# Two-layer RMS-normed trunk: retention and pooling, banded attention, squared-ReLU MLPs

A Trainium2 kernel in raw Bass, and a series of changes to it. Each change is traced through the code, then its result is given.

The residual stream lives in `X` as eight tiles of 128 by 1024, and the projections run as units of matmuls on the tensor engine, each into one half of `PU`, with operands split into high and low parts. The sync queue streams the weights into `raw`, ACT and DVE split them, and GpSimd loads tables, spills and reloads `X`, builds the attention bias and stores the output. Layer 0 mixes by retention heads and causal pooling windows, layer 1 by banded attention in pairs, and each is followed by a squared-ReLU MLP in `FB` blocks. Each engine runs its own instruction stream, and counting semaphores such as `unit_done`, `unit_read`, `w_lo`, `a_ready` and `r_ready` order writers and readers across them. `PM` is shared in turn by the norm sums, the value transposes, the retention scores, the pooling products and the group norm.

## The inputs

The reference program's inputs, by name, type and shape:

~~~text
x: float32 [1, 1024, 1024]
mix_norm: float32 [2, 1024]
ffn_norm: float32 [2, 1024]
w_ffn_in: float32 [2, 1024, 4096]
w_ffn_out: float32 [2, 4096, 1024]
ab_w_in: float32 [1, 1024, 2560]
ab_gn_gain: float32 [1, 512]
ab_w_pool: float32 [1, 4, 128, 128]
ab_pool_scale: float32 [1, 512]
ab_w_out: float32 [1, 1024, 1024]
c_w_qkv: float32 [1, 1024, 3072]
c_rel_bias: float32 [1, 16, 257]
c_w_out: float32 [1, 1024, 1024]
final_norm: float32 [1024]
~~~

## The kernel

This version passes the check below. Parts that the changes do not touch are left out, as marked.

~~~python
from contextlib import ExitStack
import concourse.bass as bass
from concourse import mybir
P = 128
D = 1024
S = 1024
KT = D // P
HALF = 512
FB = 4
RET_HEADS = 4
POOL_WINDOWS = (2, 4, 8, 16)
POOL_GROUPS = len(POOL_WINDOWS)
EDGE = POOL_WINDOWS[-1]
ATT_GROUPS = 8
DH = 64
QT = S // P
BAND = 640
REL = 256
REL_ROW = 383
RMS_EPS = 1e-6
GN_EPS = 1e-5
MASKED = -1e30
N_OUT0 = 4 * RET_HEADS + POOL_GROUPS
N_MLP0 = N_OUT0 + KT
N_ATT = N_MLP0 + 2 * KT * FB
N_OUT1 = N_ATT + 3 * ATT_GROUPS
N_MLP1 = N_OUT1 + KT
N_UNITS = N_MLP1 + 2 * KT * FB
def head_pair(h):
    return 0 if isinstance(h, int) and h == 0 else 2 * h + POOL_GROUPS // 2
def head_tile(h):
    return 0 if isinstance(h, int) and h == 0 else h + POOL_GROUPS
EARLY = 3
def squares(v, m):
    return KT * v + m + 1 - EARLY
RET_STEPS = [(max(HALF * half, P * j), HALF * (half + 1) - max(HALF * half, P * j), j)
             for half in (0, 1) for j in range(4 * (half + 1))]
N_RET = len(RET_STEPS)
C_ID = 0
C_GAIN = C_ID + P
C_GN = C_GAIN + 5 * KT
C_PS = C_GN + RET_HEADS
C_CNT = C_PS + POOL_GROUPS
C_ALL = C_CNT + POOL_GROUPS * EDGE
F32 = mybir.dt.float32
F32R = mybir.dt.float32r
ALU = mybir.AluOpType
ACT = mybir.ActivationFunctionType
class Chain:
    def __init__(self, eng, sem):
        self.eng, self.sem, self.base, self.k = eng, sem, 0, 0
    def link(self, ins):
        ins.then_inc(self.sem, 1)
        self.k += 1
        self.eng.wait_ge(self.sem, self.base + self.k)
    def enter(self, i, per):
        outer = (self.base, self.k)
        self.base, self.k = self.base + self.k + i * per, 0
        return outer
    def leave(self, outer, per, count):
        assert self.k == per, (self.k, per)
        self.base, self.k = outer[0], outer[1] + per * count
def trunk_kernel(nc, weights, x_in, small, rot, decay, w_pool, rel, out, spill):
    with ExitStack() as ctx:
        def sb(name, shape, dt=F32):
            return ctx.enter_context(nc.sbuf_tensor(name, shape, dt))
        def sem(name):
            return ctx.enter_context(nc.semaphore(name))
        def next_place():
            return (nc.sbuf_base + 31) // 32 * 32
        x_at = next_place()
        X = sb("X", [P, KT, S])
# ... lines 73 to 80 left out
        R = sb("R", [P, S])
        t_at = next_place()
        T = sb("T", [P, 4, S])
        C = sb("C", [P, C_ALL])
# ... lines 85 to 88 left out
        WP = sb("WP", [P, POOL_GROUPS * P])
        PU = ctx.enter_context(nc.psum_tensor("PU", [P, 4, HALF], F32))
        PM = ctx.enter_context(nc.psum_tensor("PM", [P, 4, HALF], F32))
# ... lines 92 to 94 left out
        OT = X[:, 2, :]
# ... lines 96 to 102 left out
        def alias(name, shape, dt, offset):
            return nc.alloc_sbuf_tensor_at(name, shape, dt, offset=offset)
# ... lines 105 to 107 left out
        VV = alias("VV", [P, QT, 2 * P], F32R, x_at + 4 * S * 5)
        PT = alias("PT", [P, 2, 2, BAND], F32R, t_at + 4 * 2 * BAND)
        B = [alias(f"B{a}", [P, S], F32, a_at + 4 * S * (KT * (a + 1) - 1)) for a in (0, 1)]
# ... lines 111 to 138 left out
        spilled = sem("spilled")
        qk_hi, qk_ready = sem("qk_hi"), sem("qk_ready")
        v_half = sem("v_half")
        av_turned, av_hi, av_ready = sem("av_turned"), sem("av_hi"), sem("av_ready")
        b_masked, b_landed, b_ready = sem("b_masked"), sem("b_landed"), sem("b_ready")
        s_done, negm_ready, exp_done, pt_done, pt_hi, pt_ready, o_done, o_free, ot_done = (
            sem("s_done"), sem("negm_ready"), sem("exp_done"), sem("pt_done"), sem("pt_hi"), sem("pt_ready"),
            sem("o_done"), sem("o_free"), sem("ot_done"))
        share_ready = sem("share_ready")
        y_ready, out_landed = sem("y_ready"), sem("out_landed")
        dve_step, act_step = sem("dve_step"), sem("act_step")
        block = ctx.enter_context(nc.Block())
        @block.sync
        def _(sp):
            sp.dma_start(raw[:, 0, :], weights[0]).then_inc(raw_landed[0], 16)
            for m in range(KT):
                sp.dma_start(X[:, m, :], x_in[m]).then_inc(x_first[m], 16)
                if m == 1:
                    sp.dma_start(raw[:, 1, :], weights[1]).then_inc(raw_landed[1], 16)
            with sp.Fori(1, N_UNITS // 2) as j:
                for s in (0, 1):
                    sp.wait_ge(w_lo, 2 * j + (s - 1))
                    sp.dma_start(raw[:, s:s + 1, :],
                                 weights[bass.ds(2 * j + s, 1)].rearrange("u p n -> p u n")).then_inc(raw_landed[s], 16)
        @block.gpsimd
        def _(pool):
            pool.dma_start(C[:, :], small).then_inc(const_landed, 16)
            for m in range(EARLY):
                pool.wait_ge(x_first[m], 16)
                if m >= 2:
                    pool.wait_ge(early_squares, 2 * m - 1)
                pool.tensor_tensor(B[min(m, 1)][:, :], X[:, m, :], X[:, m, :], ALU.mult).then_inc(early_squares, 1)
                if m:
                    pool.wait_ge(early_squares, 2 * m)
                    pool.tensor_tensor(B[0][:, :], B[0][:, :], B[1][:, :], ALU.add).then_inc(early_squares, 1)
            pool.dma_start(T[:, 0:2, :], rot).then_inc(rot_landed, 16)
            pool.dma_start(WP[:, :], w_pool).then_inc(wp_landed, 16)
            pool.wait_ge(r_ready, 1)
            pool.dma_start(dec, decay[0]).then_inc(dec_landed, 16)
            pool.wait_ge(pool_mm, POOL_GROUPS)
            with pool.Fori(1, RET_HEADS) as h:
                pool.wait_ge(p_ready, h * N_RET)
                pool.dma_start(X[:, 7:8, :], decay[bass.ds(h, 1)].rearrange("h p n -> p h n")).then_inc(dec_landed, 16)
            pool.wait_ge(pv_done, RET_HEADS * N_RET)
            for m in (0, 1, 3, 6, 7):
                pool.dma_start(X[:, m, :], x_in[m]).then_inc(x_landed[m], 16)
            pool.wait_ge(a_ready, KT)
            for m in (2, 4, 5):
                pool.dma_start(X[:, m, :], x_in[m]).then_inc(x_landed[m], 16)
            for m in range(KT):
                pool.wait_ge(unit_read, N_ATT - KT + m + 1)
                pool.dma_start(spill[m], X[:, m, :]).then_inc(spilled, 16)
            pool.wait_ge(spilled, 16 * KT)
            pool.wait_ge(r_ready, 3)
            for a in (0, 1):
                pool.memset(bias[a][0:DH, BAND - DH:BAND], MASKED).then_inc(b_masked, 1)
                pool.memset(bias[a][DH:P, 0:DH], MASKED).then_inc(b_masked, 1)
            def bias_tiles(g):
                for a in (0, 1):
                    pool.dma_start(rel_t[a], bass.AP(tensor=rel.tensor, offset=g * (2 * REL_ROW) + a * REL_ROW,
                                                     ap=[[1, P], [1, REL]])).then_inc(b_landed, 16)
                pool.wait_ge(b_landed, g * 32 + 32)
                for a in (0, 1):
                    for rows, first, end in ((slice(0, DH), 0, BAND - DH), (slice(DH, P), DH, BAND)):
                        near = rel_t[a][rows, REL - (end - (BAND - REL)):REL][:, ::-1]
                        far = rel_t[a][rows, REL - 1:REL].to_broadcast([DH, BAND - REL - first])
                        zero = row[rows, 48:49]
                        for to, of in ((slice(BAND - REL, end), near), (slice(first, BAND - REL), far)):
                            pool.tensor_tensor(bias[a][rows, to], of, zero.to_broadcast([DH, to.stop - to.start]),
                                               ALU.add).then_inc(b_ready, 1)
            bias_tiles(0)
            with pool.Fori(1, ATT_GROUPS) as g:
                pool.wait_ge(negm_ready, g * (2 * QT))
                bias_tiles(g)
            pool.wait_ge(a_ready, KT * (FB + 2))
            for m in range(KT):
                pool.dma_start(X[:, m, :], spill[m]).then_inc(x_landed[m], 16)
            for m in range(KT):
                pool.wait_ge(y_ready, m + 1)
                pool.dma_start(out[m], X[:, m, :]).then_inc(out_landed, 16)
            pool.wait_ge(out_landed, 16 * KT)
        @block.tensor
        def _(pe):
            def tiles(j, s, hi, lo, ks, ready=None, base=0):
                for k in ks:
                    if ready is not None:
                        pe.wait_ge(ready, base + k + 1)
                    for n, (w, x) in enumerate(((W_hi, hi), (W_hi, lo), (W_lo, hi))):
                        for half in (0, 1):
                            last = pe.matmul(PU[:, 2 * s + half, :], w[:, s, k, :],
                                             x[:, k, HALF * half:HALF * (half + 1)],
                                             start=(k == 0 and n == 0), stop=(k == KT - 1 and n == 2))
                return last
            def enter_unit(j, s):
                pe.wait_ge(w_lo, 2 * j + s + 1)
                if not (isinstance(j, int) and j == 0):
                    pe.wait_ge(unit_read, 2 * j + s - 1)
            def unit(j, s, hi, lo, ready=None, base=0, between=None, tile=KT - 2):
                enter_unit(j, s)
                if between is not None:
                    tiles(j, s, hi, lo, range(tile), ready, base)
                    between()
                last = tiles(j, s, hi, lo, range(tile if between is not None else 0, KT), ready, base)
                last.then_inc(unit_done, 1)
            def phase(j0, hi, lo, ready, base, norm=None, pairs=KT // 2):
                unit(j0, 0, hi, lo, ready, base, between=None if norm is None else (lambda: norm_sums(norm)),
                     tile=KT - 1)
# ... lines 246 to 249 left out
            def sums(to, of):
                for c in range(QT):
                    last = pe.matmul(to[:, c:c + 1], of[:, P * c:P * (c + 1)], ones_h[:, 0:1], start=True, stop=True)
                return last
            def spread_out(to, cols):
                for c in range(QT):
                    last = pe.matmul(to[:, P * c:P * (c + 1)], root[:, cols + c:cols + c + 1].to_broadcast([P, P]),
                                     ident, start=True, stop=True)
                return last
            def norm_sums(v):
                pe.wait_ge(ss_added, squares(v, KT - 1))
                sums(PM[:, 0, :], R).then_inc(stat_done, 1)
            def spread(v):
                pe.wait_ge(inv_ready, v + 1)
                spread_out(PMf[:, 0:S], QT).then_inc(spread_done, 1)
            def group_mean(h):
                pe.wait_ge(o_evac, 2 * h + 2)
                for half in (0, 1):
                    last = pe.matmul(PM[:, half, :], ones_h[:, :], OT[:, HALF * half:HALF * (half + 1)],
                                     start=True, stop=True)
                last.then_inc(gn_mean, 1)
            def group_var(h):
                pe.wait_ge(gn_sq, h + 1)
                sums(PM[:, 2, :], sq_head).then_inc(gn_var, 1)
            def group_spread(h):
                pe.wait_ge(gn_inv, h + 1)
                spread_out(PMf[:, S:2 * S], 3 * QT).then_inc(gn_spread, 1)
            def turn_v(h):
                pe.wait_ge(unit_read, 2 * head_pair(h) + 3)
                for c in range(QT):
                    last = pe.transpose(PMf[:, P * c:P * (c + 1)], vT[:, P * c:P * (c + 1)], ident)
                last.then_inc(v_turned, 1)
            def retention(h, first):
                pe.wait_ge(v_ready, h + 1)
                pe.wait_ge(rotated, 2 * h + 2)
                if not first:
                    pe.wait_ge(a_src, h + POOL_GROUPS)
                for x in range(N_RET + 3):
                    if x >= 3:
                        y = x - 3
                        q0, n, kt = RET_STEPS[y]
                        pe.wait_ge(p_ready, h * N_RET + (y + 1))
                        if kt == 0 and q0:
                            pe.wait_ge(o_evac, 2 * h + 1)
                        end = kt == (3 if q0 < HALF else 7)
                        pe.matmul(PM[:, 3, q0 % HALF:q0 % HALF + n], V[:, P * kt:P * (kt + 1)], probs[y % 3][:, 0:n],
                                  start=(kt == 0), stop=end).then_inc(pv_done, 1)
                    if x < N_RET:
                        q0, n, kt = RET_STEPS[x]
                        pe.matmul(PM[:, x % 3, 0:n], kT[:, P * kt:P * (kt + 1)], qT[:, q0:q0 + n],
                                  start=True, stop=True).then_inc(score_done, 1)
            def pool_product(i):
                if i == 0:
                    pe.wait_ge(wp_landed, 16)
                pe.wait_ge(pooled, i + 1)
                if i >= 1:
                    pe.wait_ge(a_src, i)
                for half in (0, 1):
                    last = pe.matmul(PM[:, 2 * (i % 2) + half, :], WP[:, P * i:P * (i + 1)],
                                     X[:, 6 + i % 2, HALF * half:HALF * (half + 1)], start=True, stop=True)
                last.then_inc(pool_mm, 1)
            pe.wait_ge(const_landed, 16)
            pe.wait_ge(const_set, 1)
            unit(0, 0, G_hi, G_lo, g_ready)
            unit(0, 1, G_hi, G_lo, between=lambda: norm_sums(0))
            spread(0)
            unit(1, 0, G_hi, G_lo)
            unit(1, 1, G_hi, G_lo, between=lambda: turn_v(0))
            retention(0, True)
            j = head_pair(0) + 2
            unit(j, 0, G_hi, G_lo)
            group_mean(0)
            unit(j, 1, G_hi, G_lo)
            group_var(0)
            unit(j + 1, 0, G_hi, G_lo, between=lambda: group_spread(0))
            pool_product(0)
            pool_product(1)
            unit(j + 1, 1, G_hi, G_lo)
            pool_product(2)
            j = head_pair(1)
            unit(j, 0, G_hi, G_lo)
            pool_product(3)
            unit(j, 1, G_hi, G_lo)
            unit(j + 1, 0, G_hi, G_lo)
            unit(j + 1, 1, G_hi, G_lo, between=lambda: turn_v(1))
            retention(1, False)
            with pe.Fori(2, RET_HEADS) as h:
                j = head_pair(h)
                unit(j, 0, G_hi, G_lo)
                group_mean(h - 1)
                unit(j, 1, G_hi, G_lo)
                group_var(h - 1)
                unit(j + 1, 0, G_hi, G_lo, between=lambda: group_spread(h - 1))
                unit(j + 1, 1, G_hi, G_lo, between=lambda: turn_v(h))
                retention(h, False)
            j, last_head = N_OUT0 // 2, RET_HEADS - 1
            enter_unit(j, 0)
            tiles(j, 0, A_hi, A_lo, range(1), a_ready)
            group_mean(last_head)
            tiles(j, 0, A_hi, A_lo, range(1, 4), a_ready)
            group_var(last_head)
            tiles(j, 0, A_hi, A_lo, range(4, KT - 1), a_ready)
            group_spread(last_head)
# ... lines 353 to 356 left out
            with pe.Fori(1, KT // 2) as i:
                for s in (0, 1):
                    unit(j + i, s, A_hi, A_lo)
            def mlp(v, n0, fill):
                phase(n0 // 2, G_hi, G_lo, g_ready, KT * v, norm=v)
                phase((n0 + KT) // 2, A_hi, A_lo, a_ready, KT * fill)
                with pe.Fori(1, FB) as fb:
                    phase(n0 // 2 + fb * KT, G_hi, G_lo, g_ready, KT * v)
                    phase((n0 + KT) // 2 + fb * KT, A_hi, A_lo, a_ready, KT * fill + fb * KT)
# ... lines 366 to 385 left out
            def first_scores(g):
                pe.wait_ge(qk_ready, 2 * g + 2)
                if not isinstance(g, int) or g:
                    pe.wait_ge(a_ready, KT * (FB + 1) + g)
                scores(g, 0)
                scores(g, 1)
# ... lines 392 to 403 left out
            def turn_values(slot, half):
                for c in range(QT // 2):
                    first = HALF * half + P * c
                    last = pe.transpose(v_ps[slot][half][:, P * c:P * (c + 1)], v_in[:, first:first + P], ident)
                last.then_inc(av_turned, 1)
            def attention(g, slot, n):
                pe.wait_ge(v_half, g + 1)
                turn_values(slot, 0)
                pe.wait_ge(unit_read, n)
                for tile in range(2 * QT):
                    t, a = tile // 2, tile % 2
# ... lines 415 to 432 left out
            def turn_output(g):
                pe.wait_ge(o_free, g * (2 * QT) + 2 * QT)
                for t in range(QT):
                    last = pe.transpose(PMf[:, P * t:P * (t + 1)], O_sb[:, t, :], ident)
                last.then_inc(ot_done, 1)
            def pair_units(g, j, slot):
                for u in range(3):
                    n = slot + u
                    unit(j + n // 2, n % 2, G_hi, G_lo, between=(lambda: first_scores(g)) if u == 2 else None)
                    if u == 0:
                        turn_output(g - 1)
# ... lines 444 to 461 left out
        def _(act):
            chain = Chain(act, act_step)
            def split_w(j, s):
                if isinstance(j, int) and 2 * j + s >= N_UNITS:
                    return
                act.wait_ge(raw_landed[s], 16 * j + 16)
                if not (isinstance(j, int) and j == 0):
                    act.wait_ge(unit_done, 2 * j + s - 1)
                act.copy(W_hi[:, s, :, :].rearrange("p k n -> p (k n)"), raw[:, s, :]).then_inc(w_hi, 1)
            def split_g(v, m, ready, count):
                at = C_GAIN + KT * v + m
                act.wait_ge(ready, count)
                act.activation(G_hi[:, m, :], X[:, m, :], ACT.Copy, scale=C[:, at:at + 1]).then_inc(g_hi, 1)
            def square_x(v, m):
                if m >= (2 if v else EARLY + 2):
                    act.wait_ge(ss_added, squares(v, m - 2))
                act.activation(T[:, 2 + m % 2, :], X[:, m, :], ACT.Square).then_inc(sq_ready, 1)
            def norm_root(v):
                act.wait_ge(stat_done, v + 1)
                act.activation(root[:, 0:QT], PM[:, 0, 0:QT], ACT.Sqrt, bias=eps[:, 0:1],
                               scale=P / D).then_inc(sd_ready, 1)
            def norm_scale(v):
                act.wait_ge(spread_done, v + 1)
                act.copy(R[:, :], PMf[:, 0:S]).then_inc(r_ready, 1)
            def split_a(at, src, m):
                act.wait_ge(a_src, at + 1)
                act.copy(A_hi[:, m, :], src).then_inc(a_hi, 1)
            split_w(0, 0)
# ... lines 490 to 500 left out
            def gn_square(h):
                act.wait_ge(gn_centered, h + 1)
                act.activation(sq_head, OT, ACT.Square).then_inc(gn_sq, 1)
            def gn_root(h):
                act.wait_ge(gn_var, h + 1)
                act.activation(root[:, 2 * QT:3 * QT], PM[:, 2, 0:QT], ACT.Sqrt, bias=eps[:, 1:2]).then_inc(gn_sd, 1)
            def gn_split(h):
                at = head_tile(h)
                act.wait_ge(a_src, at + 1)
                act.copy(A_hi[:, bass.ds(at, 1), :], T[:, 3:4, :]).then_inc(a_hi, 1)
            def copy_v(h):
                act.wait_ge(v_turned, h + 1)
                act.copy(V, PMf[:, 0:S]).then_inc(v_ready, 1)
            def head_end(h):
                j = head_pair(h)
                act.wait_ge(unit_read, 2 * j + 4)
                act.activation(T[:, 3, :], gate, ACT.Sigmoid).then_inc(gate_exp, 1)
                for half in (0, 1):
                    act.wait_ge(pv_done, h * N_RET + (4 if half == 0 else N_RET))
                    act.copy(OT[:, HALF * half:HALF * (half + 1)], PM[:, 3, :]).then_inc(o_evac, 1)
            split_w(1, 1)
# ... lines 522 to 544 left out
            with act.Fori(2, RET_HEADS) as h:
# ... lines 546 to 553 left out
                split_w(j + 2, 1)
                head_end(h)
            gn_square(RET_HEADS - 1)
            gn_root(RET_HEADS - 1)
            gn_split(RET_HEADS - 1)
            def finish_norm(v, j0):
                for m in range(KT):
                    split_w(j0 + 1 + m // 2, m % 2)
                    if v < 4:
                        split_g(v, m, unit_read, 2 * j0 + m + 1)
                    else:
                        act.wait_ge(unit_read, 2 * j0 + m + 1)
                    square_x(v, m)
                norm_root(v)
                norm_scale(v)
            def mlp_in(n0, fill, fb):
                per = 2
                with act.Fori(0, KT // 2) as i:
                    outer = chain.enter(i, per)
                    for s in (0, 1):
                        act.wait_ge(unit_read, n0 + fb * (2 * KT) + 2 * i + (s + 1))
                        chain.link(act.activation(T[:, 2 + s, :], T[:, s, :], ACT.Square))
                        act.copy(A_hi[:, bass.ds(2 * i + s, 1), :], T[:, 2 + s:3 + s, :]).then_inc(a_hi, 1)
                        split_w(n0 // 2 + fb * KT + i + 1, s)
                    chain.leave(outer, per, KT // 2)
            def mlp(v, n0, fill):
                per = KT
                with act.Fori(0, FB - 1) as fb:
                    outer = chain.enter(fb, per)
                    mlp_in(n0, fill, fb)
                    with act.Fori(0, KT // 2) as i:
                        for s in (0, 1):
                            split_w((n0 + KT) // 2 + fb * KT + i + 1, s)
                    chain.leave(outer, per, FB - 1)
                mlp_in(n0, fill, FB - 1)
                finish_norm(v, (n0 + KT) // 2 + (FB - 1) * KT)
            finish_norm(1, N_OUT0 // 2)
            mlp(2, N_MLP0, 1)
            def exp_tile(g, tile):
                a, w = tile % 2, min(BAND, P * (tile // 2 + 1))
                act.wait_ge(negm_ready, g * (2 * QT) + (tile + 1))
                act.activation(prob[a][:, 0:w], prob[a][:, 0:w], ACT.Exp, scale=-1.0,
                               bias=row[:, tile:tile + 1], accum_out=row[:, 16 + tile:17 + tile]).then_inc(exp_done, 1)
            def values_hi(g, slot, half):
                act.wait_ge(av_turned, 2 * g + half + 1)
                act.copy(VV[:, QT // 2 * half:QT // 2 * (half + 1), 0:P],
                         v_ps[slot][half].rearrange("p (k n) -> p k n", k=QT // 2)).then_inc(av_hi, 1)
# ... lines 601 to 610 left out
            def hi_parts(u, g, n):
                act.wait_ge(unit_read, n)
                src, to = (q_in, Q_s) if u == 0 else (k_in, K_s)
                for a in (0, 1):
                    own = slice(DH * a, DH * (a + 1))
                    act.copy(to[a][own, :], src[own, :]).then_inc(qk_hi, 1)
            def output_hi(g):
                act.wait_ge(ot_done, g + 1)
                act.copy(A_hi[:, bass.ds(g, 1), :] if not isinstance(g, int) else A_hi[:, g, :],
                         PMf[:, 0:S] if isinstance(g, int) else
                         PMf[:, 0:S].rearrange("p (o n) -> p o n", o=1)).then_inc(a_hi, 1)
# ... lines 622 to 643 left out
        def _(dve):
            chain = Chain(dve, dve_step)
            link = chain.link
            def banks(s):
                return PUf[:, S * s:S * (s + 1)]
            def split_w(j, s):
                if isinstance(j, int) and 2 * j + s >= N_UNITS:
                    return
                dve.wait_ge(w_hi, 2 * j + s + 1)
                dve.tensor_tensor(W_lo[:, s, :, :].rearrange("p k n -> p (k n)"), raw[:, s, :],
                                  W_hi[:, s, :, :].rearrange("p k n -> p (k n)").bitcast(F32),
                                  ALU.subtract).then_inc(w_lo, 1)
            def split_g(v, m):
                at = C_GAIN + KT * v + m
                dve.wait_ge(g_hi, KT * v + m + 1)
                dve.scalar_tensor_tensor(out=G_lo[:, m, :], in0=X[:, m, :], scalar=C[:, at:at + 1],
                                         in1=G_hi[:, m, :].bitcast(F32), op0=ALU.mult,
                                         op1=ALU.subtract).then_inc(g_ready, 1)
            def add_squares(v, m):
                dve.wait_ge(sq_ready, squares(v, m))
                buffer = T[:, 2 + m % 2, :]
                if m == 0:
# ... lines 666 to 669 left out
                else:
                    dve.wait_ge(ss_added, squares(v, m) - 1)
                    dve.tensor_tensor(R[:, :], R[:, :], buffer, ALU.add).then_inc(ss_added, 1)
            def inverse_root(v):
                dve.wait_ge(sd_ready, v + 1)
                dve.reciprocal(root[:, QT:2 * QT], root[:, 0:QT]).then_inc(inv_ready, 1)
                dve.wait_ge(r_ready, v + 1)
            def done(j, s):
                dve.wait_ge(unit_done, 2 * j + s + 1)
            dve.memset(ones_h[:, :], 1.0 / P)
# ... lines 680 to 691 left out
            inverse_root(0)
            def rotate(j, s, dst, before):
                done(j, s)
                if not (isinstance(before, int) and before == 0):
                    dve.wait_ge(rotated, before)
                dve.tensor_tensor(dst, banks(s), cosR, ALU.mult)
                dve.tensor_tensor(T[0:64, 2, :], banks(s)[64:128], sinR[0:64], ALU.mult)
                ins = dve.tensor_tensor(T[64:128, 2, :], banks(s)[0:64], sinR[64:128], ALU.mult)
                ins.then_inc(unit_read, 1)
                dve.wait_ge(unit_read, 2 * j + s + 1)
                dve.tensor_tensor(dst, dst, T[:, 2, :], ALU.add).then_inc(rotated, 1)
            def gn_center(h):
                dve.wait_ge(gn_mean, h + 1)
                dve.tensor_tensor(OT, OT, PMf[:, 0:S], ALU.subtract).then_inc(gn_centered, 1)
            def gn_scale(h):
                dve.wait_ge(gn_sd, h + 1)
                dve.reciprocal(root[:, 3 * QT:4 * QT], root[:, 2 * QT:3 * QT]).then_inc(gn_inv, 1)
                dve.wait_ge(gn_spread, h + 1)
                link(dve.tensor_tensor(T[:, 3, :], PMf[:, S:2 * S], OT, ALU.mult))
                gain = C[:, C_GN + h:C_GN + h + 1] if isinstance(h, int) else C[:, bass.ds(h + C_GN, 1)]
                dve.scalar_tensor_tensor(out=T[:, 3, :], in0=T[:, 3, :], scalar=gain, in1=gate, op0=ALU.mult,
                                         op1=ALU.mult).then_inc(a_src, 1)
                at = head_tile(h)
                dve.wait_ge(a_hi, at + 1)
                dve.tensor_tensor(A_lo[:, bass.ds(at, 1), :], T[:, 3:4, :], A_hi[:, bass.ds(at, 1), :].bitcast(F32),
                                  ALU.subtract).then_inc(a_ready, 1)
            def head(h, norm=True):
                j = head_pair(h)
                after_pooling = isinstance(h, int) and h == 1
                if after_pooling:
                    dve.wait_ge(a_ready, POOL_GROUPS)
                rotate(j, 0, qT, 2 * h)
                split_w(j + 1, 0)
                if norm:
                    gn_center(h - 1)
                if after_pooling:
                    dve.wait_ge(rotated, 2 * h + 1)
                    pool_scale(3)
                    dve.wait_ge(a_ready, POOL_GROUPS + 1)
                rotate(j, 1, kT, 2 * h + 1)
                split_w(j + 1, 1)
                if norm:
                    gn_scale(h - 1)
                done(j + 1, 0)
                dve.tensor_tensor(vT, banks(0), R[:, :], ALU.mult).then_inc(unit_read, 1)
                split_w(j + 2, 0)
                head_end(h)
            def head_end(h):
                j = head_pair(h)
                done(j + 1, 1)
                dve.tensor_tensor(gate, banks(1), R[:, :], ALU.mult).then_inc(unit_read, 1)
                split_w(j + 2, 1)
                dve.wait_ge(dec_landed, 16 * h + 16)
                for x, (q0, n, kt) in enumerate(RET_STEPS):
                    dve.wait_ge(score_done, h * N_RET + (x + 1))
                    if x >= 3:
                        dve.wait_ge(pv_done, h * N_RET + (x - 2))
                    dve.tensor_tensor(probs[x % 3][:, 0:n], PM[:, x % 3, 0:n],
                                      dec[:, q0 - P * kt:q0 - P * kt + n], ALU.mult).then_inc(p_ready, 1)
                dve.wait_ge(gate_exp, h + 1)
                dve.tensor_tensor(gate, gate, T[:, 3, :], ALU.mult)
            def pool_window(j, s, i):
                done(j, s)
                if i:
                    dve.wait_ge(pooled, i)
                tok = X[:, 0, :]
                ins = dve.tensor_tensor(tok, banks(s), R[:, :], ALU.mult)
                ins.then_inc(unit_read, 1)
                dve.wait_ge(unit_read, 2 * j + s + 1)
                cur = tok
                for step in range(i + 1):
                    lag = 1 << step
                    nxt = X[:, 1 if step % 2 == 0 else 3, :]
                    dve.tensor_copy(nxt[:, 0:lag], cur[:, 0:lag])
                    link(dve.tensor_tensor(nxt[:, lag:S], cur[:, lag:S], cur[:, 0:S - lag], ALU.add))
                    cur = nxt
                y = X[:, 6 + i % 2, :]
                if i >= 2:
                    dve.wait_ge(pool_mm, i - 1)
                cnt = C[:, C_CNT + EDGE * i:C_CNT + EDGE * (i + 1)]
                link(dve.tensor_tensor(y[:, 0:EDGE], cur[:, 0:EDGE], cnt, ALU.mult))
                dve.tensor_tensor(y[:, 0:EDGE], y[:, 0:EDGE], tok[:, 0:EDGE], ALU.subtract)
                dve.scalar_tensor_tensor(out=y[:, EDGE:S], in0=cur[:, EDGE:S], scalar=1.0 / POOL_WINDOWS[i],
                                         in1=tok[:, EDGE:S], op0=ALU.mult, op1=ALU.subtract).then_inc(pooled, 1)
            def pool_scale(i):
                dve.wait_ge(pool_mm, i + 1)
                dve.wait_ge(a_ready, i + 1)
                dve.tensor_scalar(T[:, 2, :], PMf[:, S * (i % 2):S * (i % 2 + 1)], C[:, C_PS + i:C_PS + i + 1],
                                  None, ALU.mult).then_inc(a_src, 1)
                dve.wait_ge(a_hi, i + 2)
                dve.tensor_tensor(A_lo[:, i + 1, :], T[:, 2, :], A_hi[:, i + 1, :].bitcast(F32),
                                  ALU.subtract).then_inc(a_ready, 1)
            done(0, 0)
            dve.tensor_tensor(vT, banks(0), R[:, :], ALU.mult).then_inc(unit_read, 1)
            dve.wait_ge(rot_landed, 16)
            link(dve.tensor_tensor(cosR, cosR, R[:, :], ALU.mult))
            link(dve.tensor_tensor(sinR, sinR, R[:, :], ALU.mult))
            rotate(0, 1, qT, 0)
            split_w(1, 1)
            rotate(1, 0, kT, 1)
            split_w(2, 0)
            head_end(0)
            j = head_pair(0) + 2
            pool_window(j, 0, 0)
            split_w(j + 1, 0)
            gn_center(0)
            pool_window(j, 1, 1)
            split_w(j + 1, 1)
            gn_scale(0)
            pool_window(j + 1, 0, 2)
            split_w(j + 2, 0)
# ... lines 803 to 806 left out
            pool_scale(2)
            head(1, norm=False)
            with dve.Fori(2, RET_HEADS) as h:
                outer = chain.enter(h - 2, 1)
# ... lines 811 to 814 left out
            def add_unit(j, s, m):
                done(j, s)
                x = X[:, m, :] if isinstance(m, int) else X[:, bass.ds(m, 1), :]
                src = banks(s) if isinstance(m, int) else banks(s).rearrange("p (o n) -> p o n", o=1)
                return dve.tensor_tensor(x, x, src, ALU.add)
            def finish_norm(v, j0, landed=0):
                for m in range(KT):
                    if landed:
                        dve.wait_ge(x_landed[m], landed)
                    add_unit(j0 + m // 2, m % 2, m).then_inc(unit_read, 1)
                    dve.wait_ge(unit_read, 2 * j0 + m + 1)
                    if v < 4:
                        split_g(v, m)
                    split_w(j0 + 1 + m // 2, m % 2)
                    add_squares(v, m)
                inverse_root(v)
            def mlp_in(n0, fill, fb):
                with dve.Fori(0, KT // 2) as i:
                    for s in (0, 1):
                        j = n0 // 2 + fb * KT + i
                        at = KT * fill + fb * KT + 2 * i + s
                        done(j, s)
                        dve.scalar_tensor_tensor(out=T[:, s, :], in0=banks(s), scalar=0.0, in1=R[:, :], op0=ALU.max,
                                                 op1=ALU.mult).then_inc(unit_read, 1)
                        dve.wait_ge(a_hi, at + 1)
                        dve.tensor_tensor(A_lo[:, bass.ds(2 * i + s, 1), :], T[:, 2 + s:3 + s, :],
                                          A_hi[:, bass.ds(2 * i + s, 1), :].bitcast(F32),
                                          ALU.subtract).then_inc(a_ready, 1)
                        split_w(j + 1, s)
            def mlp(v, n0, fill):
                with dve.Fori(0, FB - 1) as fb:
                    mlp_in(n0, fill, fb)
                    with dve.Fori(0, KT // 2) as i:
                        for s in (0, 1):
                            j = (n0 + KT) // 2 + fb * KT + i
                            add_unit(j, s, 2 * i + s).then_inc(unit_read, 1)
                            split_w(j + 1, s)
                mlp_in(n0, fill, FB - 1)
                finish_norm(v, (n0 + KT) // 2 + (FB - 1) * KT)
            finish_norm(1, N_OUT0 // 2, landed=16)
            mlp(2, N_MLP0, 1)
            dve.wait_ge(spilled, 16 * KT)
            def output(g, tile, part):
                t, a = tile // 2, tile % 2
                to, share = O_sb[:, t, DH * a:DH * (a + 1)], row[:, 32 + tile:33 + tile]
                of = O_ps[a][:, P * part + DH * a:P * part + DH * (a + 1)]
                if part == 0:
                    dve.wait_ge(share_ready, g * (2 * QT) + (tile + 1))
                    dve.wait_ge(o_done, g * (2 * QT) + (tile + 1))
                    link(dve.tensor_scalar(to, of, share, None, ALU.mult))
                else:
                    dve.scalar_tensor_tensor(out=to, in0=of, scalar=share, in1=to, op0=ALU.mult,
                                             op1=ALU.add).then_inc(o_free, 1)
            def biased(g, tile):
# ... lines 869 to 876 left out
            def values_lo(g, slot, half):
                tokens = slice(QT // 2 * half, QT // 2 * (half + 1))
                dve.wait_ge(av_hi, 2 * g + half + 1)
                dve.tensor_tensor(VV[:, tokens, P:2 * P], v_ps[slot][half].rearrange("p (k n) -> p k n", k=QT // 2),
                                  VV[:, tokens, 0:P].bitcast(F32), ALU.subtract).then_inc(av_ready, 1)
# ... lines 882 to 898 left out
            def output_lo(g):
                dve.wait_ge(a_hi, KT * (FB + 1) + g + 1)
                dve.tensor_tensor(A_lo[:, bass.ds(g, 1), :], PMf[:, 0:S].rearrange("p (o n) -> p o n", o=1),
                                  A_hi[:, bass.ds(g, 1), :].bitcast(F32), ALU.subtract).then_inc(a_ready, 1)
            def pair(g, j, slot):
                def at(u):
                    return j + (slot + u) // 2, (slot + u) % 2
                done(*at(0))
                dve.scalar_tensor_tensor(out=q_in, in0=banks(at(0)[1]), scalar=DH ** -0.5, in1=R[:, :],
                                         op0=ALU.mult, op1=ALU.mult).then_inc(unit_read, 1)
                dve.wait_ge(qk_hi, 4 * g + 2)
                for a in (0, 1):
# ... lines 911 to 916 left out
                done(*at(1))
                dve.tensor_tensor(k_in, banks(at(1)[1]), R[:, :], ALU.mult).then_inc(unit_read, 1)
                dve.wait_ge(unit_read, 2 * at(1)[0] + (at(1)[1] + 1))
                for a in (0, 1):
                    own, other = slice(DH * a, DH * (a + 1)), slice(DH * (1 - a), DH * (2 - a))
# ... lines 922 to 934 left out
                for half, read in ((0, v_half), (1, unit_read)):
                    part = slice(HALF * half, HALF * (half + 1))
                    dve.tensor_tensor(v_in[:, part], banks(at(2)[1])[:, part], R[:, part], ALU.mult).then_inc(read, 1)
                attention(g, slot)
                split_w(j + (slot + 4) // 2, slot)
# ... lines 940 to 943 left out
                outer = chain.enter(i, 2 * per)
                for b in (1, 2):
                    pair(2 * i + b, j + 3 * i + 3 * b // 2, 3 * b % 2)
                chain.leave(outer, 2 * per, ATT_GROUPS // 2 - 1)
            g = ATT_GROUPS - 1
            pair(g, j + 3 * g // 2, 3 * g % 2)
            output_lo(g)
            finish_norm(3, N_OUT1 // 2, landed=32)
            mlp(4, N_MLP1, FB + 2)
            for m in range(KT):
                at = C_GAIN + KT * 4 + m
                dve.scalar_tensor_tensor(out=X[:, m, :], in0=X[:, m, :], scalar=C[:, at:at + 1], in1=R[:, :],
                                         op0=ALU.mult, op1=ALU.mult).then_inc(y_ready, 1)
def _units(w):
    rows, cols = w.shape[0] // D, w.shape[1] // P
    return w.reshape(rows, KT, P, cols, P).transpose(0, 3, 2, 1, 4).reshape(rows * cols, P, D)
def _tables():
    import numpy as np
    f = np.float32
    half = P // 2
    inv_freq = f(1.0) / np.power(f(10000.0), np.linspace(0.0, 1.0, half, dtype=f), dtype=f)
    ang = (np.arange(S, dtype=f)[:, None] * inv_freq[None, :]).astype(f).T
    cos, sin = np.cos(ang.astype(np.float64)), np.sin(ang.astype(np.float64))
    rot = np.stack([np.concatenate([cos, cos]), np.concatenate([-sin, sin])], 1).astype(f)
    p, c = np.arange(P)[:, None], np.arange(S)[None, :]
    log_g = np.log1p(-np.exp2(-5.0 - np.arange(RET_HEADS)))
    decay = np.exp(np.abs(c - p)[None] * log_g[:, None, None])
    decay = np.where(c // DH < p // DH, 0.0, decay) * P ** -0.5
    tokens = np.arange(EDGE) + 1
    cnt = np.concatenate([1.0 / np.minimum(tokens, w) for w in POOL_WINDOWS])
    return rot, decay.astype(f), cnt.astype(f)
def kernel(x, mix_norm, ffn_norm, w_ffn_in, w_ffn_out, ab_w_in, ab_gn_gain, ab_w_pool, ab_pool_scale, ab_w_out,
# ... lines 976 to 995 left out
    def mlp(layer):
        for fb in range(FB):
            parts.append(_units(w_ffn_in[layer][:, fb * D:(fb + 1) * D]))
            parts.append(_units(w_ffn_out[layer][fb * D:(fb + 1) * D]))
# ... lines 1000 to 1024 left out
    args = [nc.dram_tensor(name, a.shape, F32, kind="ExternalInput").ap() for name, a in arrays.items()]
    out = nc.dram_tensor("out", (KT, P, S), F32, kind="ExternalOutput").ap()
    spill = nc.dram_tensor("spill", (KT, P, S), F32).ap()
# ... lines 1028 to 1031 left out
~~~

## The check

Each version is built for the chip and then run in the instruction-level simulator with its race detector on. The run must end, and the outputs must be finite and agree with the reference within bounds. A version can fail by a data race (a PSUM bank conflict among them), a semaphore race, a deadlock, NaN or inf, wrong values, a read of memory that it has not written, or a refusal by the build. The simulator fills memory that was never written with NaN and refuses most reads of bytes that still belong to an earlier tile.

## Change 1, to the kernel above

~~~diff
--- before.py
+++ after.py
@@ -31,6 +31,7 @@
 def head_tile(h):
     return 0 if isinstance(h, int) and h == 0 else h + POOL_GROUPS
 EARLY = 3
+LATE = 3
 def squares(v, m):
     return KT * v + m + 1 - EARLY
 RET_STEPS = [(max(HALF * half, P * j), HALF * (half + 1) - max(HALF * half, P * j), j)
@@ -145,7 +146,7 @@
             sem("s_done"), sem("negm_ready"), sem("exp_done"), sem("pt_done"), sem("pt_hi"), sem("pt_ready"),
             sem("o_done"), sem("o_free"), sem("ot_done"))
         share_ready = sem("share_ready")
-        y_ready, out_landed = sem("y_ready"), sem("out_landed")
+        y_gain, y_ready, y_late, out_landed = sem("y_gain"), sem("y_ready"), sem("y_late"), sem("out_landed")
         dve_step, act_step = sem("dve_step"), sem("act_step")
         block = ctx.enter_context(nc.Block())
         @block.sync
@@ -213,10 +214,10 @@
             pool.wait_ge(a_ready, KT * (FB + 2))
             for m in range(KT):
                 pool.dma_start(X[:, m, :], spill[m]).then_inc(x_landed[m], 16)
-            for m in range(KT):
-                pool.wait_ge(y_ready, m + 1)
-                pool.dma_start(out[m], X[:, m, :]).then_inc(out_landed, 16)
-            pool.wait_ge(out_landed, 16 * KT)
+            pool.wait_ge(r_ready, 5)
+            for m in range(KT - LATE, KT):
+                pool.wait_ge(y_gain, m + 1)
+                pool.tensor_tensor(X[:, m, :], X[:, m, :], R[:, :], ALU.mult).then_inc(y_late, 1)
         @block.tensor
         def _(pe):
             def tiles(j, s, hi, lo, ks, ready=None, base=0):
@@ -564,6 +565,10 @@
                     else:
                         act.wait_ge(unit_read, 2 * j0 + m + 1)
                     square_x(v, m)
+                    if v == 4:
+                        at = C_GAIN + KT * v + m
+                        act.wait_ge(sq_ready, squares(v, m))
+                        act.activation(X[:, m, :], X[:, m, :], ACT.Copy, scale=C[:, at:at + 1]).then_inc(y_gain, 1)
                 norm_root(v)
                 norm_scale(v)
             def mlp_in(n0, fill, fb):
@@ -950,10 +955,9 @@
             output_lo(g)
             finish_norm(3, N_OUT1 // 2, landed=32)
             mlp(4, N_MLP1, FB + 2)
-            for m in range(KT):
-                at = C_GAIN + KT * 4 + m
-                dve.scalar_tensor_tensor(out=X[:, m, :], in0=X[:, m, :], scalar=C[:, at:at + 1], in1=R[:, :],
-                                         op0=ALU.mult, op1=ALU.mult).then_inc(y_ready, 1)
+            for m in range(KT - LATE):
+                dve.wait_ge(y_gain, m + 1)
+                dve.tensor_tensor(X[:, m, :], X[:, m, :], R[:, :], ALU.mult).then_inc(y_ready, 1)
 def _units(w):
     rows, cols = w.shape[0] // D, w.shape[1] // P
     return w.reshape(rows, KT, P, cols, P).transpose(0, 3, 2, 1, 4).reshape(rows * cols, P, D)
~~~

The final scaling is split: ACT multiplies each X tile by its gain in place, DVE multiplies the first five by R and GpSimd the last three, and GpSimd's loop of stores to `out` is removed. Two things are to be checked: whether each in-place gain write to X follows the Square that reads that tile, and whether every tile of `out` is stored and awaited before the run ends.

In `finish_norm` with v = 4, ACT first passes `act.wait_ge(unit_read, 2 * j0 + m + 1)`, so DVE's `add_unit` has written `X[:, m, :]`. `square_x` then issues the Square that increments `sq_ready`. `squares(4, m)` is 8 * 4 + m + 1 - 3 = m + 30, the count that this Square brings. `act.wait_ge(sq_ready, squares(v, m))` stands between it and the in-place `ACT.Copy`, and `y_gain` orders the copy before either multiply by R. The first place holds.

The deleted loop issued `pool.dma_start(out[m], X[:, m, :])` for m from 0 to 7 and awaited `out_landed` at 16 * KT = 128. GpSimd's block now ends with three multiplies that increment `y_late`, and DVE's with five that increment `y_ready`. SP's block still ends with the weight loop, whose destination is `raw`.

The scaled tiles therefore stay in `X` in SBUF. `out` keeps the fill of unwritten memory, so all 8 * 128 * 1024 elements are NaN.

Verdict: it produces NaN or inf.

Result: the version produced NaN or inf.

~~~text
output 0 (1, 1024, 1024): relative error nan (under 2e-2 is asked for); farthest at (0, 0, 0): nan for 0.018023276701569557; 1048576 of 1048576 elements are not finite
~~~

## Change 2, to the kernel above

~~~diff
--- before.py
+++ after.py
@@ -31,6 +31,7 @@
 def head_tile(h):
     return 0 if isinstance(h, int) and h == 0 else h + POOL_GROUPS
 EARLY = 3
+LATE = 3
 def squares(v, m):
     return KT * v + m + 1 - EARLY
 RET_STEPS = [(max(HALF * half, P * j), HALF * (half + 1) - max(HALF * half, P * j), j)
@@ -145,7 +146,7 @@
             sem("s_done"), sem("negm_ready"), sem("exp_done"), sem("pt_done"), sem("pt_hi"), sem("pt_ready"),
             sem("o_done"), sem("o_free"), sem("ot_done"))
         share_ready = sem("share_ready")
-        y_ready, out_landed = sem("y_ready"), sem("out_landed")
+        y_gain, y_ready, y_late, out_landed = sem("y_gain"), sem("y_ready"), sem("y_late"), sem("out_landed")
         dve_step, act_step = sem("dve_step"), sem("act_step")
         block = ctx.enter_context(nc.Block())
         @block.sync
@@ -160,6 +161,13 @@
                     sp.wait_ge(w_lo, 2 * j + (s - 1))
                     sp.dma_start(raw[:, s:s + 1, :],
                                  weights[bass.ds(2 * j + s, 1)].rearrange("u p n -> p u n")).then_inc(raw_landed[s], 16)
+            for m in (0, 5, 1, 2, 6, 3, 4, 7):
+                if m < KT - LATE:
+                    sp.wait_ge(y_ready, m + 1)
+                else:
+                    sp.wait_ge(y_late, m - (KT - LATE) + 1)
+                sp.dma_start(out[m], X[:, m, :]).then_inc(out_landed, 16)
+            sp.wait_ge(out_landed, 16 * KT)
         @block.gpsimd
         def _(pool):
             pool.dma_start(C[:, :], small).then_inc(const_landed, 16)
@@ -213,10 +221,10 @@
             pool.wait_ge(a_ready, KT * (FB + 2))
             for m in range(KT):
                 pool.dma_start(X[:, m, :], spill[m]).then_inc(x_landed[m], 16)
-            for m in range(KT):
-                pool.wait_ge(y_ready, m + 1)
-                pool.dma_start(out[m], X[:, m, :]).then_inc(out_landed, 16)
-            pool.wait_ge(out_landed, 16 * KT)
+            pool.wait_ge(r_ready, 5)
+            for m in range(KT - LATE, KT):
+                pool.wait_ge(y_gain, m + 1)
+                pool.tensor_tensor(X[:, m, :], X[:, m, :], R[:, :], ALU.mult).then_inc(y_late, 1)
         @block.tensor
         def _(pe):
             def tiles(j, s, hi, lo, ks, ready=None, base=0):
@@ -564,6 +572,10 @@
                     else:
                         act.wait_ge(unit_read, 2 * j0 + m + 1)
                     square_x(v, m)
+                    if v == 4:
+                        at = C_GAIN + KT * v + m
+                        act.wait_ge(sq_ready, squares(v, m))
+                        act.activation(X[:, m, :], X[:, m, :], ACT.Copy, scale=C[:, at:at + 1]).then_inc(y_gain, 1)
                 norm_root(v)
                 norm_scale(v)
             def mlp_in(n0, fill, fb):
@@ -950,10 +962,9 @@
             output_lo(g)
             finish_norm(3, N_OUT1 // 2, landed=32)
             mlp(4, N_MLP1, FB + 2)
-            for m in range(KT):
-                at = C_GAIN + KT * 4 + m
-                dve.scalar_tensor_tensor(out=X[:, m, :], in0=X[:, m, :], scalar=C[:, at:at + 1], in1=R[:, :],
-                                         op0=ALU.mult, op1=ALU.mult).then_inc(y_ready, 1)
+            for m in range(KT - LATE):
+                dve.wait_ge(y_gain, m + 1)
+                dve.tensor_tensor(X[:, m, :], X[:, m, :], R[:, :], ALU.mult).then_inc(y_ready, 1)
 def _units(w):
     rows, cols = w.shape[0] // D, w.shape[1] // P
     return w.reshape(rows, KT, P, cols, P).transpose(0, 3, 2, 1, 4).reshape(rows * cols, P, D)
~~~

The final scaling is split among ACT, DVE and GpSimd, and the stores to `out` move to the sync queue in an interleaved order. Two things are to be checked: whether each store's wait on `y_ready` or `y_late` covers the last write of the tile it reads, and whether ACT's in-place gain on X follows `square_x`'s read and precedes the multiply by R.

DVE's last loop runs m from 0 to 4 and increments `y_ready` once per multiply; VectorE's queue is strict FIFO by the Trainium skill's PSUM page, so `sp.wait_ge(y_ready, m + 1)` covers tile m. GpSimd multiplies tiles 5, 6 and 7, bringing `y_late` to 1, 2 and 3, which are the values of `m - (KT - LATE) + 1`. The order 0, 5, 1, 2, 6, 3, 4, 7 asks for at most 5 and 3, as many as are supplied. Eight stores bring `out_landed` to 128, the `16 * KT` that SP awaits. Each store follows its tile's last write.

For tile m the Square brings `sq_ready` to `squares(4, m)` = m + 30. `act.wait_ge(sq_ready, squares(v, m))` holds the in-place gain until that read is complete. The gain then increments `y_gain`, and both multiply loops wait for m + 1 of its eight increments.

R is final as well: GpSimd waits for `r_ready` 5, and DVE's `inverse_root(4)` ends with `dve.wait_ge(r_ready, v + 1)`, the same count.

Verdict: it passes the check.

Result: the version passed the check.

## Change 3, on top of change 2

~~~diff
--- before.py
+++ after.py
@@ -221,10 +221,10 @@
             pool.wait_ge(a_ready, KT * (FB + 2))
             for m in range(KT):
                 pool.dma_start(X[:, m, :], spill[m]).then_inc(x_landed[m], 16)
-            pool.wait_ge(r_ready, 5)
-            for m in range(KT - LATE, KT):
-                pool.wait_ge(y_gain, m + 1)
-                pool.tensor_tensor(X[:, m, :], X[:, m, :], R[:, :], ALU.mult).then_inc(y_late, 1)
+            for m in range(KT):
+                pool.wait_ge(y_ready, m + 1)
+                pool.dma_start(out[m], X[:, m, :]).then_inc(out_landed, 16)
+            pool.wait_ge(out_landed, 16 * KT)
         @block.tensor
         def _(pe):
             def tiles(j, s, hi, lo, ks, ready=None, base=0):
~~~

GpSimd's multiplication of the last three X tiles by R is replaced by a loop that stores all eight tiles to `out`, while the sync queue's stores stay. Two things are to be checked: whether `y_ready` reaches every count that GpSimd's loop awaits, and whether `y_late` is still incremented as often as the sync queue's waits require.

DVE's last loop is `for m in range(KT - LATE):`, five multiplies, so `y_ready` ends at 5. GpSimd's new loop awaits 1 through 8 and would block at m = 5, where it needs 6.

The three removed multiplies carried the increments of `y_late`, which now stays 0. SP's second store, m = 5, needs 1, so that wait cannot pass either.

Both loops make their first store before those waits. Once `y_ready` is 1, SP passes `sp.wait_ge(y_ready, m + 1)` and issues `sp.dma_start(out[m], X[:, m, :])` for m = 0. GpSimd, which SP's later stall does not hold, passes `pool.wait_ge(y_ready, m + 1)` and issues `pool.dma_start(out[m], X[:, m, :])` for the same m. Neither awaits `out_landed` before its store, and the Trainium skill's DMA page names the completion semaphore as the ordering that a kernel author has between DMAs. The two writes of `out[0]` race before the starved waits can end the run as a deadlock. Both carry the same bytes, so a chip would suffer from the hang alone.

Verdict: it fails with a data race.

Result: the version failed with a data race.

~~~text
RaceCondition: Single-core race (core 0)
WRITE(out) without proper synchronization with prior op WRITE(out) that updates out_landed to 16, but this WRITE only waited on out_landed >= 0. Both are SDMA packets (numbered per (queue, engine) ring, over the whole run, in the order their producers registered them): prior is packets on HWDGE queue of SP (qSPDynamicHW) engines 0,1,2,3,4,5,6,7,8,9,10,11,12,13,14,15 (#196 on engine 0); current is packets on SWDGE queue 0 (qPoolDynamic) engines 0,1,2,3,4,5,6,7,8,9,10,11,12,13,14,15 (#47 on engine 0): different DMA queues, and nothing but a waited semaphore orders packets across queues. Remedy:  [cut]
[cut]
~~~
